# A change to a kernel

A Trainium2 kernel in Tile. Each change is traced through the code before it is run; then its result is given, and at the end why.

## The inputs

From the reference program:

~~~python
D_MODEL = 2048
BATCH = 1
SEQ = 1024
DEPTH = 1
GRID_W = 64
CTX_LEN = 256
N_MOD = 6
ATT_HEADS = 8
ATT_HEAD_DIM = 64
ATT_V_DIM = 2 * ATT_HEAD_DIM
QK_WIDTH = ATT_HEADS * 2 * ATT_HEAD_DIM
ATT_WIDTH = ATT_HEADS * ATT_V_DIM
Q_BLOCK = 128
ROPE_BASE = 10000.0
AXIS_ROT = ATT_HEAD_DIM // 2
POOL_WINDOWS = (2, 4, 8, 16)
POOL_GROUPS = len(POOL_WINDOWS)
POOL_WIDTH = D_MODEL // 4
POOL_GROUP_DIM = POOL_WIDTH // POOL_GROUPS
CONV_WIDTH = D_MODEL // 4
CONV_K = 3
MIX_WIDTH = ATT_WIDTH + POOL_WIDTH + CONV_WIDTH
IN_WIDTH = 2 * QK_WIDTH + ATT_WIDTH + POOL_WIDTH + 3 * CONV_WIDTH
SPLIT_POINTS = (QK_WIDTH, 2 * QK_WIDTH, 2 * QK_WIDTH + ATT_WIDTH,
                2 * QK_WIDTH + ATT_WIDTH + POOL_WIDTH,
                2 * QK_WIDTH + ATT_WIDTH + POOL_WIDTH + CONV_WIDTH,
                2 * QK_WIDTH + ATT_WIDTH + POOL_WIDTH + 2 * CONV_WIDTH)
N_EXPERTS = 16
EXPERT_FF = 1024
CAP_FACTOR = 2
EPS = 1e-6
kernel_name = 'hybrid_parallel_group_dit_block'
def setup_inputs(seed: int = 0) -> dict:
    key = jax.random.key(seed)
    ks = jax.random.split(key, 24)
    nrm = lambda k, s: jax.random.normal(k, s, jnp.float32)
    D, L = D_MODEL, DEPTH
    return {
        'x': nrm(ks[0], (BATCH, SEQ, D)),
        'c': nrm(ks[1], (BATCH, D)),
        'ctx': nrm(ks[2], (BATCH, CTX_LEN, D)),
        'c_ctx': nrm(ks[3], (D,)),
        'w_ada': nrm(ks[4], (L, D, N_MOD * D)) * (0.5 * D ** -0.5),
        'b_ada': nrm(ks[5], (L, N_MOD * D)) * 0.02,
        'norm1_g': 1.0 + 0.02 * nrm(ks[6], (L, D)),
        'norm2_g': 1.0 + 0.02 * nrm(ks[7], (L, D)),
        'w_in': nrm(ks[8], (L, D, IN_WIDTH)) * D ** -0.5,
        'w_out': nrm(ks[9], (L, MIX_WIDTH, D)) * MIX_WIDTH ** -0.5,
        'lambda_q1': 0.1 * nrm(ks[10], (L, ATT_HEAD_DIM)),
        'lambda_k1': 0.1 * nrm(ks[11], (L, ATT_HEAD_DIM)),
        'lambda_q2': 0.1 * nrm(ks[12], (L, ATT_HEAD_DIM)),
        'lambda_k2': 0.1 * nrm(ks[13], (L, ATT_HEAD_DIM)),
        'subln_g': 1.0 + 0.02 * nrm(ks[14], (L, ATT_V_DIM)),
        'pool_w': nrm(ks[15], (L, POOL_GROUPS, POOL_GROUP_DIM, POOL_GROUP_DIM)) * POOL_GROUP_DIM ** -0.5,
        'pool_scale': 1.0 + 0.1 * nrm(ks[16], (L, POOL_WIDTH)),
        'conv_w': nrm(ks[17], (L, CONV_K, CONV_WIDTH)) * CONV_K ** -0.5,
        'w_router': nrm(ks[18], (L, D, N_EXPERTS)) * D ** -0.5,
        'w_gate': nrm(ks[19], (L, N_EXPERTS, D, EXPERT_FF)) * D ** -0.5,
        'w_up': nrm(ks[20], (L, N_EXPERTS, D, EXPERT_FF)) * D ** -0.5,
        'w_down': nrm(ks[21], (L, N_EXPERTS, EXPERT_FF, D)) * EXPERT_FF ** -0.5,
        'final_g': 1.0 + 0.02 * nrm(ks[22], (D,)),
    }
def setup_inputs(seed=0):
    import zlib
    import numpy as np
    out = dict(_drawn_inputs(seed))
    spreads = {}
    factors = {'norm1_g': 6.595,
     'norm2_g': 28.19,
     'lambda_q1': 200.0,
     'lambda_k1': 2.9,
     'lambda_q2': 47.152,
     'lambda_k2': 25.696,
     'subln_g': 174.259,
     'pool_scale': 22.465,
     'final_g': 22.914,
     'ctx': 2.851,
     'c_ctx': 4.211}
    for name, (base, spread) in spreads.items():
        noise = np.random.default_rng([zlib.crc32(name.encode()), seed]).standard_normal(out[name].shape)
        drawn = base * np.exp(spread * noise) if base else spread * noise
        out[name] = __import__('jax').numpy.asarray(drawn.astype(out[name].dtype))
    for name, factor in factors.items():
        out[name] = (out[name] * factor).astype(out[name].dtype)
    return out
~~~

## The kernel

This version passes the check below. Parts that the changes do not touch are left out, as marked.

~~~python
from contextlib import ExitStack
import numpy as np
import concourse.bass as bass
import concourse.tile as tile
from concourse import mybir
from concourse._compat import with_exitstack
F32 = mybir.dt.float32
F32R = mybir.dt.float32r
BF16 = mybir.dt.bfloat16
I32 = mybir.dt.int32
U32 = mybir.dt.uint32
AF = mybir.ActivationFunctionType
ALU = mybir.AluOpType
AX = mybir.AxisListType.X
PSUM = bass.MemoryType.PSUM
DRAM = bass.MemoryType.DRAM
P = 128
D = 2048
KT = D // P
SEQ = 1024
CTX = 256
NKEY = CTX + SEQ
NA = 768
QB = 256
NQB = SEQ // QB
HEADS = 8
NE = 16
CAP = 128
FF = 1024
NFT = FF // P
EPS = 1e-6
# ... lines 32 to 34 left out
def shape_consts():
    ident = np.eye(P, dtype=np.float32)
    sel = np.zeros((P, 2), np.float32)
    sel16 = np.zeros((P, 16), np.float32)
    for p in range(P):
        if p % 32 < 2:
            sel[p, p % 32] = 1.0
        if p % 32 < 16:
# ... lines 43 to 49 stand in the diff
    ang = np.concatenate([row[:, None] * inv, col[:, None] * inv], axis=1).astype(np.float32)
    c, s = np.cos(ang).T, np.sin(ang).T
    cosT = np.concatenate([c, c, c, c], axis=0)
    sinT = np.concatenate([-s, s, -s, s], axis=0)
    rope = np.stack([cosT, sinT]).astype(np.float32)
    inv_cnt = np.zeros((4, SEQ), np.float32)
    for g, w in enumerate(POOL_WINDOWS):
        lo = np.clip(t - w // 2, 0, SEQ)
        hi = np.clip(t + w - w // 2, 0, SEQ)
        inv_cnt[g] = np.float32(1.0) / (hi - lo).astype(np.float32)
    return np.ascontiguousarray(cst), rope, inv_cnt
def bcast(ap, n=P):
    return bass.AP(tensor=ap.tensor, offset=ap.offset, ap=[[0, n]] + [list(a) for a in ap.ap])
def raw(ap):
    return ap.bitcast(F32)
class Pools:
# ... lines 66 to 68 left out
    def __call__(self, name, bufs=1, side=None, space=None):
# ... lines 70 to 80 left out
    def close(self, *names):
        for n in names:
            self.open.pop(n).__exit__(None, None, None)
# ... lines 84 to 91 left out
def block_kernel(tc, I, out, dbg=None):
    nc = tc.nc
    pe, act, dve, gp, sp = nc.tensor, nc.scalar, nc.vector, nc.gpsimd, nc.sync
    mk = Pools(tc)
    dbg = dbg or {}
    def mm(o, l, r, start=True, stop=True):
        return pe.matmul(o, l, r, start=start, stop=stop, skip_group_check=True)
    dr = mk("dram", space=DRAM)
    kS = [dr.tile([P, 2, NKEY], F32R, name=f"kS{h}") for h in range(HEADS)]
    qS = [dr.tile([P, 2, SEQ], F32R, name=f"qS{h}") for h in range(HEADS)]
    vS = [dr.tile([P, 2, NKEY], F32R, name=f"vS{h}") for h in range(HEADS)]
# ... lines 103 to 118 stand in the diff
    xc_pool = mk("xc", bufs=1, side="left")
    adump = mk("adump", bufs=1, side="left")
    xn_pool = mk("xn", bufs=2, side="left")
    vecs = adump.tile([P, 512], F32, name="vecs", tag="dump")
    va, vb, lam_in = vecs[:, 0:128], vecs[:, 128:256], vecs[:, 256:512].rearrange("p (j n) -> p j n", j=4)
    sp.dma_start(va[0:96], I["b_ada"].rearrange("o (r c) -> (o r) c", c=P))
    sp.dma_start(va[96:112], I["norm1_g"].rearrange("o (r c) -> (o r) c", c=P))
    sp.dma_start(va[112:128], I["norm2_g"].rearrange("o (r c) -> (o r) c", c=P))
    sp.dma_start(vb[0:16], I["c"].rearrange("o (r c) -> (o r) c", c=P))
    sp.dma_start(vb[16:32], I["c_ctx"].rearrange("(r c) -> r c", c=P))
    sp.dma_start(vb[32:33], I["subln_g"])
    sp.dma_start(vb[33:37], I["pool_scale"].rearrange("o (r c) -> (o r) c", c=P))
# ... lines 131 to 147 left out
    s0C = cp.tile([P, NQB, HEADS, 2], F32, name="s0C")
    lsm = cp.tile([P, 8], F32, name="lsm")
    def hc_tile(name):
        return hC.tile([P, 4, QB], F32R, name=name, tag="hc")
    ptr = mk("ptr", bufs=2, side="left", space=PSUM)
    def tr_bank(name, pool=None):
        return (pool or ptr).tile([P, 512], F32, name=name, tag="tr")
# ... lines 155 to 175 left out
    def ada_block(m, j):
        pm = pada.tile([P, 512], F32, name="ada_ps", tag="ada")
        for hb in range(2):
            c0 = m * D + j * 512 + hb * 256
            for u in range(4):
                pool = adap if ada_n[0] % 3 == 0 else ada2[0]
                ada_n[0] += 1
                wt = pool.tile([P, 4, 256], F32, name="ada_w", tag="ada_w")
                sp.dma_start(wt, w_ada[u * 512:(u + 1) * 512, c0:c0 + 256].rearrange("(k p) n -> p k n", p=P))
                for g in range(4):
                    mm(pm[32 * g:32 * g + 32, hb * 256:hb * 256 + 256], st[:, 4 * u + g, :], wt[:, g, :],
                       start=(u == 0), stop=(u == 3))
        sb = adump.tile([P, 512], F32, name="ada_s", tag="dump")
        act.copy(sb, pm)
        pc = pada.tile([P, 512], F32, name="ada_pc", tag="ada")
        for q in range(4):
            mm(pc[:, 2 * q:2 * q + 2], sb[:, q * P:(q + 1) * P], sel2)
        v = pc[:, 0:8].rearrange("p (q s) -> p s q", s=2)
        ks = slice(4 * j, 4 * j + 4)
        bc = b_col[:, m * KT + 4 * j:m * KT + 4 * j + 4]
        dve.tensor_tensor(mods[:, m, ks], v[:, 0, :], bc, op=ALU.add)
        dve.tensor_tensor(modc[:, m, ks], v[:, 1, :], bc, op=ALU.add)
        if m == 1:
# ... lines 199 to 205 stand in the diff
            if k == 0:
                dve.tensor_scalar(a, wt, st[:, k, 0:1], None, op0=ALU.mult)
            else:
                dve.scalar_tensor_tensor(a, wt, st[:, k, 0:1], a, op0=ALU.mult, op1=ALU.add)
        pc = pada.tile([P, 512], F32, name="ada_pc", tag="ada")
        for q in range(8):
            mm(pc[:, q:q + 1], a[:, q * P:(q + 1) * P], onec)
# ... lines 213 to 229 stand in the diff
        xt = pool.tile([P, D], F32, name=name, tag="xn")
        sp.dma_start(xt, src)
        dump = [adump.tile([P, D // 2], BF16, name="dump", tag="dump") for _ in range(2)]
        rms_stats(xt, j, dump)
        dve.tensor_scalar(xt, xt, rst[:, j:j + 1], None, op0=ALU.mult)
        return xt
    for i in range(8):
        src = I["x"][0, i * P:(i + 1) * P] if i < 6 else I["ctx"][0, (i - 6) * P:(i - 5) * P]
        xt = norm_tile(xn_pool, src, i, "xt")
        for g in range(4):
            t = pga.tile([P, 512], F32, name="trx", tag="gx1")
            for q in range(4):
# ... lines 242 to 251 stand in the diff
    mk.close("xn")
    ada2 = [mk("ada2", bufs=4, side="left")]
    hx = [None] * KT
    hc = [None] * 4
    def modulate(j):
        ch, cl = hc_tile(f"hch{j}"), hc_tile(f"hcl{j}")
        hc[j] = (ch, cl)
        for q in range(4):
            k = 4 * j + q
            hi = ring.tile([P, NA], F32R, name=f"hxh{k}")
            lo = ring.tile([P, NA], F32R, name=f"hxl{k}")
            hx[k] = (hi, lo)
# ... lines 264 to 277 left out
    class ChunkA:
        def __init__(self, off, with_ctx):
            self.off, self.with_ctx = off, with_ctx
            self.x1 = pga.tile([P, 512], F32, name="g_x1", tag="gx1")
# ... lines 282 to 284 left out
        def step(self, k):
            if k // 8 not in self.u:
                self.u[k // 8] = w_unit(w_in, k // 8 * 8, self.off, wA, 2, 2, dve)
            s = self.u[k // 8]
            hi, lo = hx[k]
            ch, cl = hc[k // 4]
            fl = lambda first, last: dict(start=(k == 0 and first), stop=(k == KT - 1 and last))
            for wl, hh, hcx, first, last in ((0, hi, ch, True, False), (0, lo, cl, False, False), (1, hi, ch, False, True)):
                w = s[:, wl, k % 8, :]
                mm(self.x1, w, hh[:, 0:512], **fl(first, last))
                mm(self.x2, w, hh[:, 512:NA], **fl(first, last))
# ... lines 296 to 304 stand in the diff
                c.step(4 * j + q)
    mk.close("ada2", "adump", "xc")
    ev = mk("ev", bufs=1, side="left")
    cosA = ev.tile([P, NA], F32, name="cosA")
    sinA = ev.tile([P, NA], F32, name="sinA")
    sp.dma_start(cosA, I["rope"][0, :, 0:NA])
    sp.dma_start(sinA, I["rope"][1, :, 0:NA])
    def hl_store(src, n, scale, dst, pool, bufs):
        p = pool.tile([P, 2, 512], F32R, name="e_hl", tag="e_hl", bufs=bufs)
        act.activation(p[:, 0, :n], src, AF.Copy, scale=scale)
        if scale == 1.0:
            dve.tensor_tensor(p[:, 1, :n], src, raw(p[:, 0, :n]), op=ALU.subtract)
        else:
# ... lines 318 to 324 stand in the diff
            act.copy(sw[32 * b:32 * b + 32, :n], ps[32 * (b ^ 1):32 * (b ^ 1) + 32])
        return r, sw
    def rope_end(r, sw, n, cos, sin, scale, dst, pool, bufs):
        dve.tensor_tensor(r[:, :n], r[:, :n], cos, op=ALU.mult)
        gp.tensor_tensor(sw[:, :n], sw[:, :n], sin, op=ALU.mult)
        dve.tensor_tensor(r[:, :n], r[:, :n], sw[:, :n], op=ALU.add)
        hl_store(r[:, :n], n, scale, dst, pool, bufs)
    later = []
    def run_later(keep=0):
        while len(later) > keep:
            later.pop(0)()
    def evac_k(h, ps, n, tok0, cos, sin, pool, bufs):
        r, sw = rope_start(ps, n, pool, bufs)
        later.append(lambda: rope_end(r, sw, n, cos, sin, 1.0, kS[h][:, :, CTX + tok0:CTX + tok0 + n], pool, bufs))
    def evac_q(h, ps, n, tok0, cos, sin, pool, bufs):
# ... lines 340 to 353 stand in the diff
        evac_k(h, c.x1, 512, 0, cosA[:, 0:512], sinA[:, 0:512], ev, 1)
        evac_k(h, c.x2, 256, 512, cosA[:, 512:NA], sinA[:, 512:NA], ev, 1)
        hl_store(c.c, CTX, 1.0, kS[h][:, :, 0:CTX], ev, 1)
    def finish_v(c, h):
        evac_v(h, c.c, CTX, 0, ev, 1)
        evac_v(h, c.x1, 512, CTX, ev, 1)
        evac_v(h, c.x2, 256, CTX + 512, ev, 1)
    def run_chunk(off, with_ctx):
        c = ChunkA(off, with_ctx)
        for k in range(KT):
# ... lines 364 to 376 left out
    for h in range(HEADS):
# ... lines 378 to 380 left out
    xb_pool = mk("xb", bufs=1, side="left")
    hb = []
    def prep_b():
        for j in range(4):
            hb.append((hc_tile(f"hbh{j}"), hc_tile(f"hbl{j}")))
# ... lines 386 to 392 stand in the diff
            for j in range(4):
                t = tr_bank("trb")
                for q in range(4):
                    k = 4 * j + q
                    pe.transpose(t[:, q * P:(q + 1) * P], xt[:, k * P:(k + 1) * P], ident)
                hi, lo = hb[j]
                for q in range(4):
                    k = 4 * j + q
                    tq = t[:, q * P:(q + 1) * P]
                    act.activation(hi[:, q, cs], tq, AF.Identity, bias=mods[:, 0, k:k + 1], scale=a_x[:, k:k + 1])
                    sc = xb_pool.tile([P, P], F32, name="xb_t", tag="xb_t", bufs=2)
                    dve.tensor_scalar(sc, tq, a_x[:, k:k + 1], mods[:, 0, k:k + 1], op0=ALU.mult, op1=ALU.add)
# ... lines 405 to 438 left out
    wB = mk("wB", bufs=1, side="left")
    evB = mk("evB", bufs=1, side="left")
    pgm = mk("pgm", bufs=1, side="left", space=PSUM)
    gm = pgm.tile([P, 512], F32, name="gm")
    psc = mk("psc", bufs=1, side="right", space=PSUM)
    sc = psc.tile([P, 2 * NKEY], F32, name="sc")
    ksp = mk("ksp", bufs=3, side="right")
    vsp = mk("vsp", bufs=1, side="right")
    qsp = mk("qsp", bufs=2, side="right")
    ep = mk("ep", bufs=2, side="right")
    wtp = mk("wtp", bufs=1, side="right")
# ... lines 450 to 456 stand in the diff
        jobs.append((order, parts, finish, start, hook))
        unit_list.extend((wap, c0, u) for u in order)
    def next_unit():
        i = pos["unit"]
        pos["unit"] += 1
        for j in range(i, min(i + LOOK, len(unit_list))):
            if j not in unit_tiles:
                wap, c0, u = unit_list[j]
                unit_tiles[j] = w_unit(wap, u * 8, c0, wB, 4, 4, gp)
        return unit_tiles.pop(i)
# ... lines 467 to 475 stand in the diff
            for kk in range(8):
                k = u * 8 + kk
                hi, lo = parts()[k // 4]
                for wl, hh in ((0, hi), (0, lo), (1, hi)):
                    mm(o, s[:, wl, kk, :], hh[:, k % 4, :], start=(n == 0), stop=(n == 3 * KT - 1))
                    n += 1
                if hook and kk % 4 == 3:
                    hook()
                yield
        finish(o)
    def run_due(everything=False):
        while due and (everything or due[0][0] <= pos["tick"]):
            due.pop(0)[1]()
# ... lines 489 to 499 stand in the diff
            else:
                try:
                    next(pos["gen"])
                except StopIteration:
# ... lines 504 to 509 stand in the diff
    sp.dma_start(sinB, I["rope"][1, :, NA:SEQ])
    class EvB:
        def tile(self, shape, dt, name, tag, bufs):
            return evB.tile([P, 2, QB] if len(shape) == 3 else [P, QB], dt, name=name, tag=tag, bufs=bufs)
    evb = EvB()
    NB = SEQ - NA
    def parts_b():
        return hb
    def b_k(h, ps):
        r, sw = rope_start(ps, NB, evb, 1)
        after(8, lambda: rope_end(r, sw, NB, cosB, sinB, 1.0, kS[h][:, :, CTX + NA:NKEY], evb, 1))
    def b_v(h, ps):
        r = evb.tile([P, 512], F32, name="e_raw", tag="e_raw", bufs=3)
# ... lines 523 to 532 left out
    def b_p(g, ps):
        evac_plain(ps, NB, pS[g][:, NA:SEQ], evb)
    def b_gb(g, ps):
        evac_plain(ps, NB, gbS[g][:, NA:SEQ], evb)
    gcr_b = {}
    def b_gc(g, ps):
        gcr_b[g] = evB.tile([P, QB], F32, name="gcrb", tag="gcrb")
        act.copy(gcr_b[g], ps)
    def b_x(g, ps):
        r = gcr_b.pop(g)
        dve.tensor_tensor(r, r, ps, op=ALU.mult)
# ... lines 544 to 550 stand in the diff
    WP = QB + 2 * HALO
    def pool_load(g, b):
        t0 = b * QB
        x = evB.tile([P, WP], F32, name="pl_x", tag="pl_x", bufs=3)
        a, e = max(t0 - HALO, 0), min(t0 + QB + HALO, SEQ)
        if a > t0 - HALO:
            gp.memset(x[:, 0:HALO], 0.0)
        if e < t0 + QB + HALO:
            gp.memset(x[:, WP - HALO:WP], 0.0)
# ... lines 560 to 563 left out
    def pool_block(g, b, x, cn):
        w = POOL_WINDOWS[g]
        y = evB.tile([P, WP], F32, name="pl_y", tag="pl_y", bufs=3)
        gp.tensor_tensor(y[:, 1:WP], x[:, 0:WP - 1], x[:, 1:WP], op=ALU.add)
        lo, hi, sh = 1, WP, 1
        while 2 * sh < w:
            y2 = evB.tile([P, WP], F32, name="pl_y", tag="pl_y", bufs=3)
            gp.tensor_tensor(y2[:, lo + sh:hi - sh], y[:, lo:hi - 2 * sh], y[:, lo + 2 * sh:hi], op=ALU.add)
            lo, hi, sh, y = lo + sh, hi - sh, 2 * sh, y2
        m = y[:, HALO:HALO + QB]
        gp.tensor_tensor(m, m, cn, op=ALU.mult)
        gp.tensor_tensor(m, m, x[:, HALO:HALO + QB], op=ALU.subtract)
        def rest():
            t = tr_bank("trp")
# ... lines 578 to 584 stand in the diff
        W = QB + 2
        z = evB.tile([P, W], F32, name="cv_z", tag="pl_x", bufs=3)
        a, e = max(t0 - 1, 0), min(t0 + QB + 1, SEQ)
        if a > t0 - 1:
            gp.memset(z[:, 0:1], 0.0)
        if e < t0 + QB + 1:
            gp.memset(z[:, W - 1:W], 0.0)
# ... lines 592 to 595 left out
    def conv_block(g, b, z, gb):
        y = evB.tile([P, QB], F32, name="e_out", tag="e_out", bufs=2)
        act.activation(y, z[:, 0:QB], AF.Copy, scale=cw_col[:, g:g + 1])
# ... lines 599 to 605 stand in the diff
    steps += [(h, 3, qt) for h in range(HEADS) for qt in range(2)]
    NS = len(steps)
    visit = [(h, b == 3) for h, b, qt in steps]
    K_, V_, Q_, E_, W_ = {}, {}, {}, {}, {}
    def load_k(v, m):
        k = ksp.tile([P, 2, NKEY], F32R, name="ks", tag="ks")
        for half in range(2):
            gp.dma_start(k[64 * half:64 * half + 64], kS[v[0]][64 * m:64 * m + 64])
# ... lines 614 to 623 left out
    def score(i, m):
        h, b, qt = steps[i]
# ... lines 626 to 634 left out
        dve.tensor_reduce(nm, s, axis=AX, op=ALU.max, negate=True)
# ... lines 636 to 642 left out
    def combine(i):
        h, b, qt = steps[i]
# ... lines 645 to 650 left out
    def turn(i, gi):
        h, b, qt = steps[i]
# ... lines 653 to 660 left out
        hi, lo = (w[:, :, qt * P:(qt + 1) * P] for w in W_[h, b][gi])
        act.copy(hi, tv)
        dve.tensor_tensor(lo, tv, raw(hi), op=ALU.subtract)
    def value(i):
        h, b, qt = steps[i]
# ... lines 666 to 669 left out
        for gi, (a, e) in enumerate(GROUPS):
            for k in range(a, e):
                hi, lo = wt[gi][0][:, k - a, :], wt[gi][1][:, k - a, :]
                for vv, ww in ((vh, hi), (vh, lo), (vl, hi)):
                    mm(o, vv[:, k, :], ww, start=(n == 0), stop=(n == 29))
                    n += 1
        at = asm.tile([P, QB], F32, name="at", tag="at")
        act.copy(at, o)
        sp.dma_start(mixS[b][h], at)
        sq = asm.tile([P, QB], F32, name="sq", tag="sq", bufs=1)
        dve.tensor_scalar(sq, at, 2.0 ** -40, 2.0 ** 37, op0=ALU.mult, op1=ALU.min)
        dve.scalar_tensor_tensor(sq, sq, -(2.0 ** 37), sq, op0=ALU.max, op1=ALU.mult)
        def rest():
            t = tr_bank("trs")
            mm(t[0:1, 0:QB], onec, sq)
# ... lines 685 to 690 stand in the diff
        run_due(True)
        mk.close("evB")
        pm["mxp"] = mk("mxp", bufs=1, side="left")
# ... lines 694 to 763 stand in the diff
        ys[f % 2] = y
        if f % 2 == 1:
            pair = (ys.pop(0), ys.pop(1))
            after(6, lambda: out_rows(b, f, pair))
    def out_rows(b, f, pair):
        t = tr_bank("tro").rearrange("p (q f n) -> p q f n", q=2, f=2)
        for qt in range(2):
# ... lines 771 to 785 stand in the diff
    pcj = [[(b_p, OFF_P, g), (b_gb, OFF_GB, g), (b_gc, OFF_GC, g), (b_x, OFF_X, g)] for g in range(4)]
# ... lines 787 to 798 stand in the diff
                    start=(lambda b=b, f=f: out_start(b, f)),
                    hook=mix_hook(b + 1) if f == KT - 1 and b < NQB - 1 else None)
    FIRST = 4 * (KT + 1)
    RATE = [8.5 if i % 2 == 0 else 17.0 for i in range(47)] + [35.0 if i % 2 == 0 else 45.0 for i in range(NS - 47)]
    with tc.manual_schedule(engines={pe.engine}):
        fill(FIRST)
# ... lines 805 to 809 left out
        load_q(*steps[0][:2])
        score(0, 0)
        fill(4)
# ... lines 813 to 827 stand in the diff
            new2 = i + 2 < NS and visit[i + 2] != visit[i + 1]
            if new2:
                load_k(visit[i + 2], 0)
                load_v(visit[i + 2], 0)
            if nxt:
                score(nxt, 0)
# ... lines 834 to 874 stand in the diff
    rowf = rowS.rearrange("(m k) n -> m (k n)", m=3)
    sp.dma_start(S2, bcast(rowf[0]))
    sp.dma_start(G2, bcast(rowf[1]))
    wr = ln.tile([P, KT, 32], F32, name="wr")
# ... lines 879 to 884 stand in the diff
            j = 10 + 2 * b + qt
            rows = slice(b * QB + qt * P, b * QB + (qt + 1) * P)
            if tiles is None:
                x1 = ln.tile([P, D], F32, name="x1r", tag="x1", bufs=2)
                sp.dma_start(x1, acc[rows])
            else:
                x1 = tiles[qt]
            h2 = ln.tile([P, D], F32, name="h2", tag="h2", bufs=2)
            rms_stats(x1, j, [h2])
            dve.scalar_tensor_tensor(h2, x1, rst[:, j:j + 1], G2, op0=ALU.mult, op1=ALU.mult)
# ... lines 895 to 928 stand in the diff
    er = mk("er", bufs=6, side="left")
    es_ = mk("es", bufs=3, side="left")
    ln2(3, x1t[3])
    units = []
    for e in range(NE):
        for k in range(KT // 2):
            units.append((e, "g", k))
            units.append((e, "u", k))
        for half in range(2):
            for k in range(4):
                units.append((e, "d", (half, k)))
    def unit_src(u):
        e, kind, k = u
        if kind == "d":
            half, kk = k
# ... lines 944 to 952 left out
    def split(i):
        if i < len(units) and i not in splits:
# ... lines 955 to 957 left out
            act.copy(s[:, 0], r)
            if i % 3 == 2:
                gp.tensor_tensor(s[:, 1], r, raw(s[:, 0]), op=ALU.subtract)
            else:
                dve.tensor_tensor(s[:, 1], r, raw(s[:, 0]), op=ALU.subtract)
            splits[i] = s
    for i in range(3):
# ... lines 965 to 997 stand in the diff
    pdn = mk("pdn", bufs=1, side="left", space=PSUM)
    pet = mk("pet", bufs=2, side="left", space=PSUM)
    M5 = ex.tile([P, D], F32, name="M5")
    sp.dma_start(M5, bcast(rowf[2]))
    FG = ex.tile([P, D], F32, name="FG")
    sp.dma_start(FG, bcast(I["final_g"]))
    def gather(e):
        xg = ex.tile([P, D], F32, name="xg", tag="xg", bufs=1)
        gp.indirect_dma_start(out=xg, out_offset=None, in_=h2S,
                              in_offset=bass.IndirectOffsetOnAxis(ap=idxT[:, e:e + 1], axis=0))
# ... lines 1008 to 1022 left out
    for e in range(NE):
# ... lines 1024 to 1056 left out
        last = e == NE - 1
# ... lines 1058 to 1061 left out
        for half in range(2):
# ... lines 1063 to 1113 left out
~~~

## The check

Each version is built for the chip and then run in the instruction-level simulator with its race detector on. The run must end, and the outputs must be finite and agree with the reference within bounds. A version can fail by a data race, a semaphore race, a deadlock, NaN or inf, wrong values, a read of memory that it has not written, or a refusal by the build. The simulator fills memory that was never written with NaN and refuses most reads of bytes that still belong to an earlier tile. Tile gives a tile its slot at its first write; tiles of one tag take their slots in the order in which the code first writes them, while other ready work may be reordered; a deadlock over slots is found when the kernel is built.

## Change 1, to the kernel above

~~~diff
--- before.py
+++ after.py
@@ -43,7 +43,7 @@
             sel16[p, p % 32] = 1.0
     ones = np.ones((P, 1), np.float32)
     mhalf = np.full((P, 16), -0.5, np.float32)
-    cst = np.concatenate([ident, sel, sel16, ones, mhalf], axis=1)
+    cst = np.concatenate([ident, sel, sel16, ones, mhalf, ident[::-1]], axis=1)
     t = np.arange(SEQ)
     row, col = (t // 64).astype(np.float32), (t % 64).astype(np.float32)
     inv = (np.float32(1.0) / (np.float32(10000.0) ** (np.arange(0, 32, 2, dtype=np.float32) / np.float32(32)))).astype(np.float32)
@@ -103,16 +103,18 @@
     pS = [dr.tile([P, SEQ], F32, name=f"pS{g}") for g in range(4)]
     gbS = [dr.tile([P, SEQ], F32, name=f"gbS{g}") for g in range(4)]
     zS = [dr.tile([P, SEQ], F32, name=f"zS{g}") for g in range(4)]
-    mixS = [dr.tile([KT, P, QB], F32, name=f"mixS{b}") for b in range(NQB)]
+    mixS = [dr.tile([HEADS, P, QB], F32, name=f"mixS{b}") for b in range(NQB)]
+    mixP = [dr.tile([P, 2, 8, QB], F32R, name=f"mixP{b}") for b in range(NQB)]
     ssS = [dr.tile([HEADS, QB], F32, name=f"ssS{b}") for b in range(NQB)]
     sclS = [dr.tile([HEADS * 2, P], F32, name=f"sclS{b}") for b in range(NQB)]
     rowS = dr.tile([48, P], F32, name="rowS")
     acc = dr.tile([SEQ, D], F32, name="acc")
     h2S = dr.tile([SEQ, D], F32, name="h2S")
     cp = mk("const", side="left")
-    cst = cp.tile([P, 163], F32, name="cst")
+    cst = cp.tile([P, 291], F32, name="cst")
     sp.dma_start(cst, I["cst"])
     ident, sel2, sel16, onec, mhalf = cst[:, 0:128], cst[:, 128:130], cst[:, 130:146], cst[:, 146:147], cst[:, 147:163]
+    anti = cst[:, 163:291]
     hC = mk("hC", bufs=8, side="left")
     wA = mk("wA", bufs=1, side="left")
     adap = mk("adap", bufs=2, side="left")
@@ -199,7 +201,7 @@
             dve.scalar_tensor_tensor(a_x[:, ks], mods[:, 1, ks], 1.0, g1_col[:, ks], op0=ALU.add, op1=ALU.mult)
             dve.scalar_tensor_tensor(a_c[:, ks], modc[:, 1, ks], 1.0, g1_col[:, ks], op0=ALU.add, op1=ALU.mult)
     def ada_late(m, j):
-        a = adap.tile([P, 1024], F32, name="ada_a", tag="ada_a", bufs=1)
+        a = ev.tile([P, 1024], F32, name="ada_a", tag="ada_a", bufs=1)
         for k in range(KT):
             wt = adap.tile([P, 1024], F32, name="ada_w", tag="ada_w")
             sp.dma_start(wt, w_ada[k * P:(k + 1) * P, m * D + j * 1024:m * D + (j + 1) * 1024])
@@ -213,17 +215,18 @@
         ks = slice(8 * j, 8 * j + 8)
         dve.tensor_tensor(mods[:, m, ks], pc[:, 0:8], b_col[:, m * KT + 8 * j:m * KT + 8 * j + 8], op=ALU.add)
     hA = mk("hA", bufs=1, side="right")
-    ring = hA.ring(99 * 1024)
+    ring = hA.ring(102 * 1024)
     xcT = xc_pool.tile([P, KT, CTX], F32, name="xcT")
-    xT = [ring.tile([P, NA], F32, name=f"xT{k}") for k in range(KT)]
+    xT2 = [ring.tile([P, 2, NA], F32, name=f"xT{k}") for k in range(KT // 2)]
+    xT = [xT2[k // 2][:, k % 2] for k in range(KT)]
     rst = cp.tile([P, 24], F32, name="rst")
-    ssq = cp.tile([P, 48], F32, name="ssq")
+    ssq = cp.tile([P, 96], F32, name="ssq")
     def rms_stats(xt, j, dump):
         n = D // len(dump)
         for i, d in enumerate(dump):
             act.activation(d, xt[:, i * n:(i + 1) * n], AF.Square, accum_out=ssq[:, j + 24 * i:j + 24 * i + 1])
-        if len(dump) > 1:
-            dve.tensor_tensor(ssq[:, j:j + 1], ssq[:, j:j + 1], ssq[:, j + 24:j + 25], op=ALU.add)
+        for i in range(1, len(dump)):
+            dve.tensor_tensor(ssq[:, j:j + 1], ssq[:, j:j + 1], ssq[:, j + 24 * i:j + 24 * i + 1], op=ALU.add)
         dve.tensor_scalar(ssq[:, j:j + 1], ssq[:, j:j + 1], 1.0 / D, EPS, op0=ALU.mult, op1=ALU.add)
         gp.tensor_tensor(rst[:, j:j + 1], ssq[:, j:j + 1], mhalf[:, 0:1], op=ALU.pow)
     def norm_tile(pool, src, j, name):
@@ -242,10 +245,10 @@
                 k = 4 * g + q
                 pe.transpose(t[:, q * P:(q + 1) * P], xt[:, k * P:(k + 1) * P], ident)
             if i < 6:
-                for q in range(4):
-                    k = 4 * g + q
+                for q in range(2):
                     eng = act.copy if q % 2 == 0 else dve.tensor_copy
-                    eng(xT[k][:, i * P:(i + 1) * P], t[:, q * P:(q + 1) * P])
+                    eng(xT2[2 * g + q][:, :, i * P:(i + 1) * P],
+                        t[:, 2 * q * P:2 * (q + 1) * P].rearrange("p (k n) -> p k n", n=P))
             else:
                 eng = act.copy if g % 2 == 0 else dve.tensor_copy
                 eng(xcT[:, 4 * g:4 * g + 4, (i - 6) * P:(i - 5) * P], t.rearrange("p (k n) -> p k n", n=P))
@@ -296,9 +299,12 @@
                 if self.with_ctx:
                     mm(self.c, w, hcx[:, k % 4, :], **fl(first, last))
     kcs = [ChunkA(OFF_K + h * P, True) for h in range(2)]
+    ada_block(0, 0)
+    ada_block(1, 0)
     for j in range(4):
-        ada_block(0, j)
-        ada_block(1, j)
+        if j < 3:
+            ada_block(0, j + 1)
+            ada_block(1, j + 1)
         modulate(j)
         for c in kcs:
             for q in range(4):
@@ -318,7 +324,7 @@
             dve.scalar_tensor_tensor(p[:, 1, :n], src, scale, raw(p[:, 0, :n]), op0=ALU.mult, op1=ALU.subtract)
         sp.dma_start(raw(dst), raw(p[:, :, :n]))
     def rope_start(ps, n, pool, bufs):
-        r = pool.tile([P, 512], F32, name="e_raw", tag="e_raw", bufs=3)
+        r = pool.tile([P, 512], F32, name="e_raw", tag="e_raw", bufs=2 if pool is ev else 3)
         act.copy(r[:, :n], ps)
         sw = pool.tile([P, 512], F32, name="e_sw", tag="e_sw", bufs=2)
         for b in range(4):
@@ -340,14 +346,14 @@
         r, sw = rope_start(ps, n, pool, bufs)
         later.append(lambda: rope_end(r, sw, n, cos, sin, 0.125, qS[h][:, :, tok0:tok0 + n], pool, bufs))
     def evac_v(h, ps, n, key0, pool, bufs):
-        r = pool.tile([P, 512], F32, name="e_raw", tag="e_raw", bufs=3)
+        r = pool.tile([P, 512], F32, name="e_raw", tag="e_raw", bufs=2 if pool is ev else 3)
         act.copy(r[:, :n], ps)
         t = tr_bank("trV")
         for q in range(n // P):
             pe.transpose(t[:, q * P:(q + 1) * P], r[:, q * P:(q + 1) * P], ident)
         hl_store(t[:, :n], n, 1.0, vS[h][:, :, key0:key0 + n], pool, bufs)
     def evac_plain(ps, n, dst, pool):
-        r = pool.tile([P, 512], F32, name="e_raw", tag="e_raw", bufs=3)
+        r = pool.tile([P, 512], F32, name="e_raw", tag="e_raw", bufs=2 if pool is ev else 3)
         act.copy(r[:, :n], ps)
         sp.dma_start(dst, r[:, :n])
     def finish_k(c, h):
@@ -386,7 +392,7 @@
         for i in range(2):
             xt = xb_pool.tile([P, D], F32, name="xt_b", tag="xn")
             sp.dma_start(xt, I["x"][0, NA + i * P:NA + (i + 1) * P])
-            dump = [xb_pool.tile([P, D // 2], BF16, name="dump_b", tag="dump") for _ in range(2)]
+            dump = [xb_pool.tile([P, D // 4], BF16, name="dump_b", tag="dump") for _ in range(4)]
             rms_stats(xt, 8 + i, dump)
             dve.tensor_scalar(xt, xt, rst[:, 8 + i:9 + i], None, op0=ALU.mult)
             cs = slice(i * P, (i + 1) * P)
@@ -450,7 +456,7 @@
     wring = wtp.ring(24 * 1024)
     asm = mk("asm", bufs=2, side="right")
     jobs, unit_list, unit_tiles = [], [], {}
-    pos = {"job": 0, "unit": 0, "tick": 0, "gen": None, "half": 0}
+    pos = {"job": 0, "unit": 0, "tick": 0, "gen": None, "half": 0, "pool": None}
     due = []
     LOOK = 3
     def add_job(wap, c0, order, parts, finish, start=None, hook=None):
@@ -467,9 +473,12 @@
     def gemm256(order, parts, finish, start, hook):
         if start:
             start()
-        half = pos["half"]
-        pos["half"] = 1 - half
-        o = gm[:, half * QB:(half + 1) * QB]
+        if pos["pool"]:
+            o = pos["pool"].tile([P, 512], F32, name="gm2", tag="gm2")[:, 0:QB]
+        else:
+            half = pos["half"]
+            pos["half"] = 1 - half
+            o = gm[:, half * QB:(half + 1) * QB]
         n = 0
         for u in order:
             s = next_unit()
@@ -489,11 +498,11 @@
     def after(n, f):
         due.append((pos["tick"] + n, f))
         due.sort(key=lambda d: d[0])
-    def fill(n):
-        for _ in range(n):
+    def fill(n, to_end=False):
+        for done in range(n):
             if pos["gen"] is None:
                 if pos["job"] == len(jobs):
-                    break
+                    return n
                 pos["gen"] = gemm256(*jobs[pos["job"]])
                 pos["job"] += 1
                 next(pos["gen"])
@@ -504,6 +513,9 @@
                     pos["gen"] = None
             pos["tick"] += 1
             run_due()
+            if to_end and pos["gen"] is None:
+                return done + 1
+        return n
     cosB = evB.tile([P, QB], F32, name="cosB")
     sinB = evB.tile([P, QB], F32, name="sinB")
     sp.dma_start(cosB, I["rope"][0, :, NA:SEQ])
@@ -544,7 +556,7 @@
         sp.dma_start(zS[g][:, NA:SEQ], r)
         for b in range(NQB):
             for f in (pool_load, conv_load):
-                after(16 * b + (6 if f is pool_load else 14), (lambda f=f, b=b: after(12, f(g, b))))
+                after(12 * b + (4 if f is pool_load else 10), (lambda f=f, b=b: after(8, f(g, b))))
     pw = evB.tile([P, 4, P], F32, name="pw")
     sp.dma_start(pw, I["pool_w"][0].rearrange("g c d -> c g d"))
     HALO = 8
@@ -578,7 +590,7 @@
             mm(t[:, 0:QB], pw[:, g], m)
             o = evB.tile([P, QB], F32, name="e_out", tag="e_out", bufs=2)
             act.activation(o, t[:, 0:QB], AF.Copy, scale=psc_col[:, g:g + 1])
-            sp.dma_start(mixS[b][8 + g], o)
+            hl_store(o, QB, 1.0, mixP[b][:, :, g, :], evb, 1)
         after(12, rest)
     def conv_load(g, b):
         t0 = b * QB
@@ -599,7 +611,7 @@
         dve.scalar_tensor_tensor(y, z[:, 1:1 + QB], cw_col[:, 4 + g:5 + g], y, op0=ALU.mult, op1=ALU.add)
         dve.scalar_tensor_tensor(y, z[:, 2:2 + QB], cw_col[:, 8 + g:9 + g], y, op0=ALU.mult, op1=ALU.add)
         gp.tensor_tensor(y, y, gb, op=ALU.mult)
-        sp.dma_start(mixS[b][12 + g], y)
+        hl_store(y, QB, 1.0, mixP[b][:, :, 4 + g, :], evb, 1)
     CH = (((0, 512), (512, 1024), (1024, 1280)), ((256, 768), (768, 1280), (0, 256)))
     GROUPS = ((0, 4), (4, 8), (8, 10))
     steps = [(h, b, qt) for h in range(HEADS) for b in range(3) for qt in range(2)]
@@ -685,6 +697,8 @@
             row = asm.tile([1, QB], F32, name="ssrow", tag="ssrow", bufs=1)
             dve.tensor_copy(row, t[0:1, 0:QB])
             sp.dma_start(ssS[b][h:h + 1], row)
+            if h == HEADS - 1:
+                norm_scales(b)
         after(8, rest)
     pm = {}
     def close_b():
@@ -694,70 +708,78 @@
     w_out = I["w_out"][0]
     mix_parts = {}
     def norm_scales(b):
-        sm = pm["mxp"].tile([P, 6, 16], F32, name="nsm", tag="nsm", bufs=1)
+        sm = cp.tile([P, 5, 16], F32, name="nsm", tag="nsm")
         ss, r0, msk, v, rs = (sm[:, i] for i in range(5))
         ss3 = ss.rearrange("p (h q) -> p h q", q=2)
         with nc.allow_non_contiguous_dma(reason="columns of a small table"):
             for qt in range(2):
                 sp.dma_start(ss3[:, :, qt], ssS[b][:, qt * P:(qt + 1) * P].rearrange("h p -> p h"))
-        dve.reciprocal(r0, s0C[:, b].rearrange("p h q -> p (h q)"))
-        dve.tensor_tensor(ss, ss, r0, op=ALU.mult)
-        dve.tensor_tensor(ss, ss, r0, op=ALU.mult)
-        dve.tensor_scalar(msk, ss, 2.0 ** 48, None, op0=ALU.is_lt)
-        dve.tensor_scalar(v, ss, 2.0 ** 47, None, op0=ALU.min)
-        dve.tensor_scalar(v, v, 2.0 ** 73, EPS, op0=ALU.mult, op1=ALU.add)
-        gp.tensor_tensor(rs, v, mhalf, op=ALU.pow)
-        dve.tensor_tensor(rs, rs, msk, op=ALU.mult)
-        dve.tensor_tensor(rs, rs, r0, op=ALU.mult)
-        t = tr_bank("trn")
-        pe.transpose(t[0:16, 0:P], rs, ident)
-        row = pm["mxp"].tile([16, P], F32, name="nrow", tag="nrow", bufs=1)
-        dve.tensor_copy(row, t[0:16, 0:P])
-        sp.dma_start(sclS[b], row)
+        def scales():
+            dve.reciprocal(r0, s0C[:, b].rearrange("p h q -> p (h q)"))
+            dve.tensor_tensor(ss, ss, r0, op=ALU.mult)
+            dve.tensor_tensor(ss, ss, r0, op=ALU.mult)
+            dve.tensor_scalar(msk, ss, 2.0 ** 48, None, op0=ALU.is_lt)
+            dve.tensor_scalar(v, ss, 2.0 ** 47, None, op0=ALU.min)
+            dve.tensor_scalar(v, v, 2.0 ** 73, EPS, op0=ALU.mult, op1=ALU.add)
+            gp.tensor_tensor(rs, v, mhalf, op=ALU.pow)
+            after(24, rows)
+        def rows():
+            dve.tensor_tensor(rs, rs, msk, op=ALU.mult)
+            dve.tensor_tensor(rs, rs, r0, op=ALU.mult)
+            after(6, turned)
+        def turned():
+            t = tr_bank("trn")
+            pe.transpose(t[0:16, 0:P], rs, ident)
+            row = cp.tile([16, P], F32, name="nrow", tag="nrow")
+            dve.tensor_copy(row, t[0:16, 0:P])
+            sp.dma_start(sclS[b], row)
+        after(16, scales)
     def load_scale(b, j):
         bc = pm["mxp"].tile([P, 4, QB], F32, name="nbc", tag="nbc", bufs=1)
         sp.dma_start(bc.rearrange("p h n -> p (h n)"), bcast(sclS[b][8 * j:8 * j + 8].rearrange("a n -> (a n)")))
         return bc
     MIX_ORDER = (2, 3, 0, 1)
-    def mix_hook(b):
+    def mix_hook(b, last=4):
         seen = []
         def hook():
             j = MIX_ORDER[len(seen)]
             if not seen:
                 mix_parts[b] = [None] * 4
-            if j == 0:
-                norm_scales(b)
-            mix_parts[b][j] = split_mix(b, j, load_scale(b, j) if j < 2 else None)
+            if len(seen) < last:
+                mix_parts[b][j] = split_mix(b, j)
             seen.append(j)
         return hook
-    def split_mix(b, j, bc):
-        r = pm["mxp"].tile([P, 4, QB], F32, name="mraw", tag="mraw", bufs=1)
-        sp.dma_start(r, mixS[b][4 * j:4 * j + 4].rearrange("k p n -> p k n"))
-        if bc is not None:
+    def split_mix(b, j):
+        hi, lo = hc_tile(f"mxh{b}_{j}"), hc_tile(f"mxl{b}_{j}")
+        if j >= 2:
+            gp.dma_start(hi, mixP[b][:, 0, 4 * j - 8:4 * j - 4, :])
+            gp.dma_start(lo, mixP[b][:, 1, 4 * j - 8:4 * j - 4, :])
+        else:
+            bc = load_scale(b, j)
+            r = pm["mxp"].tile([P, 4, QB], F32, name="mraw", tag="mraw", bufs=2)
+            sp.dma_start(r, mixS[b][4 * j:4 * j + 4].rearrange("k p n -> p k n"))
             dve.scalar_tensor_tensor(r, r, sg_col, bc, op0=ALU.mult, op1=ALU.mult)
-        hi, lo = hc_tile(f"mxh{b}_{j}"), hc_tile(f"mxl{b}_{j}")
-        act.copy(hi, r)
-        dve.tensor_tensor(lo, r, raw(hi), op=ALU.subtract)
+            act.copy(hi, r)
+            dve.tensor_tensor(lo, r, raw(hi), op=ALU.subtract)
         return hi, lo
     x1t = {}
     ys = {}
     def out_start(b, f):
         if b == 0 and f == 0:
             close_b()
-            hook = mix_hook(0)
-            for _ in range(4):
-                hook()
+            for j in (0, 1):
+                mix_parts[0][j] = split_mix(0, j)
         if b == 3 and f == 0:
             x1t[b] = []
             for qt in range(2):
                 x1 = pm["ln"].tile([P, D], F32, name="x1", tag="x1q", bufs=2)
                 sp.dma_start(x1, I["x"][0, b * QB + qt * P:b * QB + (qt + 1) * P])
                 x1t[b].append(x1)
-        elif b < 3 and f % 4 == 0:
+        elif b < 3 and f % 2 == 0:
             for qt in range(2):
-                x1 = pm["mxp"].tile([P, 512], F32, name="x1", tag="x1", bufs=4)
-                sp.dma_start(x1, I["x"][0, b * QB + qt * P:b * QB + (qt + 1) * P, f * P:(f + 4) * P])
-                x1t[b, f // 4, qt] = x1
+                x1 = pm["mxp"].tile([P, 256], F32, name="x1", tag="x1", bufs=4)
+                sp.dma_start(x1, I["x"][0, b * QB + qt * P:b * QB + (qt + 1) * P, f * P:(f + 2) * P])
+                x1t[b, f // 2, qt] = x1
     def out_finish(b, f, ps):
         y = pm["mxp"].tile([P, QB], F32, name="oy", tag="oy", bufs=4)
         act.activation(y, ps, AF.Copy, scale=mods[:, 2, f:f + 1])
@@ -771,15 +793,15 @@
             for i in range(2):
                 pe.transpose(t[:, qt, i, :], pair[i][:, qt * P:(qt + 1) * P], ident)
         for qt in range(2):
-            x1 = x1t[b][qt] if b == 3 else x1t[b, f // 4, qt]
-            fo = f if b == 3 else f % 4
+            x1 = x1t[b][qt] if b == 3 else x1t[b, f // 2, qt]
+            fo = f if b == 3 else 1
             xs = x1[:, (fo - 1) * P:(fo + 1) * P]
             dve.tensor_tensor(xs, xs, t[:, qt].rearrange("p f n -> p (f n)"), op=ALU.add)
             rows = slice(b * QB + qt * P, b * QB + (qt + 1) * P)
             if b == 3 and f == KT - 1:
                 sp.dma_start(acc[rows], x1)
-            elif b < 3 and f % 4 == 3:
-                sp.dma_start(acc[rows, (f - 3) * P:(f + 1) * P], x1)
+            elif b < 3:
+                sp.dma_start(acc[rows, (f - 1) * P:(f + 1) * P], x1)
     def job_b(f, off, i, hook=None):
         add_job(w_in, off + i * P, (0, 1), parts_b, lambda ps: f(i, ps), hook=hook)
     kv_jobs = [[(b_k, OFF_K, h), (b_v, OFF_V, h)] for h in range(HEADS)]
@@ -787,12 +809,12 @@
     pc = sum(pcj, [])
     qj = [(b_q, OFF_Q, h) for h in range(HEADS)]
     seq = kv_jobs[0] + kv_jobs[1]
-    seq += kv_jobs[2] + kv_jobs[3] + qj[0:5]
-    seq += kv_jobs[4] + kv_jobs[5] + pc[0:5]
-    seq += kv_jobs[6] + kv_jobs[7] + pc[5:10]
-    seq += pc[10:16] + qj[5:8]
+    seq += kv_jobs[2] + kv_jobs[3] + pc[0:5]
+    seq += kv_jobs[4] + kv_jobs[5] + pc[5:10]
+    seq += kv_jobs[6] + kv_jobs[7] + pc[10:16]
+    seq += qj
     for n, (f, off, i) in enumerate(seq):
-        job_b(f, off, i)
+        job_b(f, off, i, mix_hook(0, 2) if n == len(seq) - 1 else None)
     for b in range(NQB):
         for f in range(KT):
             add_job(w_out, f * P, (1, 0), (lambda b=b: mix_parts[b]), (lambda ps, b=b, f=f: out_finish(b, f, ps)),
@@ -813,15 +835,15 @@
         score(0, 1)
         fill(4)
         combine(0)
-        owed = 0.0
+        want = [0.0]
         waiting = None
         for i in range(NS):
             h, b, qt = steps[i]
-            owed += RATE[i]
-            def part(x):
-                global_n = int(owed * x)
-                fill(global_n)
-                return global_n
+            owed = RATE[i]
+            def part(x, last=False):
+                want[0] += owed * x
+                n = max(int(want[0]), 0)
+                want[0] -= fill(n, True)
             nxt = i + 1 if i + 1 < NS else None
             if i + 2 < NS and steps[i + 2][2] == 0:
                 load_q(*steps[i + 2][:2])
@@ -834,41 +856,40 @@
                 if new2:
                     load_k(visit[i + 2], 1)
             if waiting is not None:
-                used = part(0.1)
+                part(0.1)
                 value(waiting)
                 if visit[waiting] != visit[i]:
                     load_v(visit[i], 1)
                 waiting = None
                 turn(i, 0)
-                used += part(0.25)
+                part(0.25)
                 if nxt:
                     score(nxt, 1)
                 turn(i, 1)
-                used += part(0.4)
+                part(0.4)
                 turn(i, 2)
             else:
-                used = part(0.1)
+                part(0.1)
                 turn(i, 0)
-                used += part(0.15)
+                part(0.15)
                 turn(i, 1)
-                used += part(0.2)
+                part(0.2)
                 if nxt:
                     score(nxt, 1)
-                used += part(0.3)
+                part(0.3)
                 turn(i, 2)
             if nxt:
                 combine(nxt)
             E_.pop((i, 0))
             if qt == 1:
                 waiting = i
-            rem = int(owed) - used
-            fill(rem)
-            owed -= used + rem
+            part(0.25)
         value(waiting)
         run_due(True)
     mk.close("asm", "wtp", "ep", "qsp", "vsp", "ksp", "psc")
     ln = mk("ln", bufs=1, side="right")
     pl = mk("pl", bufs=1, side="right", space=PSUM)
+    pos["pool"] = mk("pg2", bufs=2, side="right", space=PSUM)
     tk = mk("tk", bufs=1, side="right")
     G2 = ln.tile([P, D], F32, name="G2")
     S2 = ln.tile([P, D], F32, name="S2")
@@ -879,6 +900,9 @@
     dve.memset(wr, 0.0)
     sp.dma_start(wr[:, :, 0:NE], I["w_router"][0].rearrange("(k p) e -> p k e", p=P))
     affT = tk.tile([NE, SEQ], F32, name="affT")
+    vals = [tk.tile([NE, CAP], F32, name=f"vals{i}") for i in range(2)]
+    idxf = [tk.tile([NE, CAP], F32, name=f"idxf{i}") for i in range(2)]
+    idxu = tk.tile([NE, CAP], U32, name="idxu")
     def ln2(b, tiles):
         h2T = ln.tile([P, KT, QB], F32, name="h2T", tag="h2T", bufs=1)
         for qt in range(2):
@@ -895,34 +919,49 @@
             dve.tensor_tensor(h2, h2, S2, op=ALU.add)
             sp.dma_start(h2S[rows], h2)
             for g in range(4):
-                t = pl.tile([P, 512], F32, name="trh", tag="tr", bufs=3)
+                t = pl.tile([P, 512], F32, name="trh", tag="tr", bufs=2)
                 for q in range(4):
                     k = 4 * g + q
                     pe.transpose(t[:, q * P:(q + 1) * P], h2[:, k * P:(k + 1) * P], ident)
                 eng = act.copy if g % 2 == 0 else dve.tensor_copy
                 eng(h2T[:, 4 * g:4 * g + 4, qt * P:(qt + 1) * P], t.rearrange("p (k n) -> p k n", n=P))
-        rl = pl.tile([P, 512], F32, name="rl", tag="rl", bufs=2)
+        rl = pl.tile([P, 512], F32, name="rl", tag="rl", bufs=1)
         for u in range(4):
             for g in range(4):
                 mm(rl[32 * g:32 * g + 32, 0:QB], wr[:, 4 * u + g, :], h2T[:, 4 * u + g, :], start=(u == 0), stop=(u == 3))
         lg = ln.tile([P, QB], F32, name="lg", tag="lg", bufs=1)
         act.copy(lg, rl[:, 0:QB])
         for qt in range(2):
-            r2 = pl.tile([P, 512], F32, name="rl2", tag="rl", bufs=2)
+            r2 = pl.tile([P, 512], F32, name="rl2", tag="rl", bufs=1)
             mm(r2[:, 0:NE], lg[:, qt * P:(qt + 1) * P], sel16)
             sm = ln.tile([P, 20], F32, name="rsm", tag="rsm", bufs=2)
             dve.tensor_reduce(sm[:, 16:17], r2[:, 0:NE], axis=AX, op=ALU.max, negate=True)
             act.activation(sm[:, 0:NE], r2[:, 0:NE], AF.Exp, bias=sm[:, 16:17], scale=1.0, accum_out=sm[:, 17:18])
             dve.reciprocal(sm[:, 18:19], sm[:, 17:18])
             dve.tensor_scalar(sm[:, 0:NE], sm[:, 0:NE], sm[:, 18:19], None, op0=ALU.mult)
-            r3 = pl.tile([P, 512], F32, name="rl3", tag="rl", bufs=2)
+            r3 = pl.tile([P, 512], F32, name="rl3", tag="rl", bufs=1)
             pe.transpose(r3[0:NE, 0:P], sm[:, 0:NE], ident)
             c0 = b * QB + qt * P
             dve.tensor_copy(affT[:, c0:c0 + P], r3[0:NE, 0:P])
     pm["ln"] = ln
-    for i, lim in enumerate((68, 102, 102)):
+    def top(part, a, b):
+        work = tk.tile([NE, NA], F32, name="work", tag="work")[:, 0:b - a]
+        src = affT[:, a:b]
+        for r in range(CAP // 8):
+            v8 = vals[part][:, 8 * r:8 * r + 8]
+            dve.max(v8, src)
+            dve.max_index(idxu[:, 8 * r:8 * r + 8], v8, src)
+            if r < CAP // 8 - 1:
+                dve.match_replace(work, v8, src, -1.0)
+            src = work
+            yield
+        dve.tensor_scalar(idxf[part], idxu, float(a), None, op0=ALU.add)
+        yield
+    for i, lim in enumerate((10, 60, 80)):
         fill(lim)
         ln2(i, None)
+    for _ in top(0, 0, NA):
+        fill(14)
     fill(10 ** 6)
     run_due(True)
     mk.close("mxp", "wB", "hC")
@@ -965,33 +1004,31 @@
         split(i)
     for i in range(3, 3 + PRE):
         fetch(i)
-    work = tk.tile([NE, SEQ], F32, name="work")
-    vals = tk.tile([NE, CAP], F32, name="vals")
-    idxu = tk.tile([NE, CAP], U32, name="idxu")
-    idxf = tk.tile([NE, CAP], F32, name="idxf")
-    src = affT
-    for r in range(CAP // 8):
-        v8 = vals[:, 8 * r:8 * r + 8]
-        dve.max(v8, src)
-        dve.max_index(idxu[:, 8 * r:8 * r + 8], v8, src)
-        if r < CAP // 8 - 1:
-            dve.match_replace(work, v8, src, -1.0)
-        src = work
-    dve.tensor_copy(idxf, idxu)
+    for _ in top(1, NA, SEQ):
+        pass
     gT = cp.tile([P, NE], F32, name="gT")
     idxT = cp.tile([P, NE], I32, name="idxT")
-    t = pl.tile([P, 512], F32, name="trk", tag="rl", bufs=2)
-    pe.transpose(t[:, 0:NE], idxf, ident[0:NE, 0:NE])
-    pe.transpose(t[:, NE:2 * NE], vals, ident[0:NE, 0:NE])
-    dve.tensor_copy(idxT, t[:, 0:NE])
-    dve.tensor_copy(gT, t[:, NE:2 * NE])
+    t = pl.tile([P, 512], F32, name="trk", tag="rl", bufs=1)
+    for i, src in enumerate((vals[0], idxf[0], vals[1], idxf[1])):
+        pe.transpose(t[:, i * NE:(i + 1) * NE], src, ident[0:NE, 0:NE])
+    lst = tk.tile([P, 4 * NE], F32, name="lst")
+    dve.tensor_copy(lst, t[:, 0:4 * NE])
+    t = pl.tile([P, 512], F32, name="trk2", tag="tr", bufs=2)
+    mm(t[:, 0:2 * NE], anti, lst[:, 2 * NE:4 * NE])
+    va, ia, vr, ir = lst[:, 0:NE], lst[:, NE:2 * NE], t[:, 0:NE], t[:, NE:2 * NE]
+    msk = tk.tile([P, NE], F32, name="msk")
+    dve.tensor_tensor(msk, va, vr, op=ALU.is_ge)
+    dve.tensor_tensor(gT, va, vr, op=ALU.max)
+    dve.tensor_tensor(ia, ia, ir, op=ALU.subtract)
+    dve.tensor_tensor(ia, ia, msk, op=ALU.mult)
+    dve.tensor_tensor(idxT, ia, ir, op=ALU.add)
     if "aff" in dbg:
         sp.dma_start(dbg["aff"], affT)
         sp.dma_start(dbg["idx"], idxT)
         sp.dma_start(dbg["gT"], gT)
         sp.dma_start(dbg["mods"], mods)
         sp.dma_start(dbg["neglam"], neglam)
-    mk.close("tk", "ln", "pl")
+    mk.close("tk", "ln", "pg2", "pl")
     mk.close("pgm", "ptr")
     ex = mk("ex", bufs=1, side="right")
     pgu = mk("pgu", bufs=1, side="left", space=PSUM)
~~~

### Trace

1. Hunks in order.
- `cst` gains a reversed identity: 291 columns, `anti = cst[:, 163:291]`.
- `mixS[b]` shrinks to 8 heads. New DRAM `mixP[b]` is `[P, 2, 8, QB]` F32R.
- `ada_a` moves from `adap` to `ev`. The ring grows 99 to 102 KiB. `xT` becomes 8 pair tiles, `ssq` 96 columns.
- Transpose evacuation goes by pairs, and `ada_block` runs one j ahead.
- `e_raw` has 2 buffers in `ev`. `dump_b` becomes 4 quarter pieces.
- `gemm256` may use a PSUM pool `pg2`. `fill` gains `to_end` and a return value.
- Pool and conv delays shorten, and their results go through `hl_store` into `mixP`.
- `norm_scales` becomes a deferred chain with `nsm` and `nrow` in `cp`. `split_mix` and `mix_hook` change; `x1` pieces become 256 wide.
- Job order changes (q jobs last). The pacing uses `want`.
- `pl` banks go 3+2 to 2+1, plus `pg2` 2. Top-k is split in two parts and merged; the limits become `(10, 60, 80)`.

2. Ring. Eight xT pairs take 8 × 6144 = 49152 of 104448 bytes, leaving 55296, which is nine k's of hi+lo. k = 9 wraps onto `xT2[0]`, whose columns k = 0, 1 are already modulated. k = 15 lands on `xT2[6]` (k = 12, 13), also already modulated. The ring's own code is left out, but the order is sound under plain wrapping.

3. `rms_stats` with four pieces at j = 9 touches 9, 33, 57, 81, inside 96. The evacuation `xT2[2 * g + q][:, :, ...]` from `t[:, 2*q*P:...]` puts k = 4g+2q and the next in the right pair. The `dump` list writes one slot in turn and no later code reads it.

4. Is `mixP` written before its hook reads it? The last job of `seq` carries `mix_hook(0, 2)`, and 8 q jobs of 17 ticks stand between it and the last `b_x`. The longest conv delay is 12·3+10+8 = 54 ticks, and pool adds 12 after its block. All four blocks are emitted first. The slices `4*j-8` give 0:4 for j = 2 and 4:8 for j = 3, matching `g` and `4 + g`.

5. Does `hc` deadlock with 8 slots all held by `hb`? The first hook fires after kk = 3 of unit 0, the last reader of `hb[0]` in the last B job; the second after kk = 7, the last reader of `hb[1]`. `out_start` takes the other four after unit 1. Every wait looks back in PE order.

6. `nsm` has one slot, and block 1's DMA can be emitted about 25 ticks after block 0's, before block 0's `turned`. Block 0's remaining reads need nothing of block 1: its PE transpose precedes block 1's, and only PE is manually ordered. The DMA can wait. `close_b` calls `run_due(True)`, whose loop also pops nested entries, so `sclS[0]` is emitted before `load_scale(0, 0)`.

7. PSUM: `ptr` 2, `pgm` 1, `pl` 3, `pg2` 2 make 8 banks. In `ln2`, `rl` is read into `lg` before `rl2` writes; `rl2` is read by the reduce and the Exp before `rl3`. One slot suffices.

8. Merge: both lists descend, and `mm(t, anti, ...)` reverses rows since `anti` is symmetric. max(a_i, b_{127-i}) gives the top 128 of the union. The mask picks the index; integers below 1024 stay exact. Each DVE instruction has at most one PSUM input, as the Trainium skill's PSUM page requires. `top(0, 0, NA)` reads columns 0:768, filled by `ln2(0..2)`.

9. SBUF: `cp` grows 512+192+320+512 = 1536 bytes. `mxp` gains 4096 for `mraw`, loses 4096 for `x1`, and loses 896 for `nsm` and `nrow`. Totals cannot be formed from the printed lines.

10. Pacing: is each `acc` block emitted before `ln2` reads it? `ln2(i, None)` executes `sp.dma_start(x1, acc[rows])`; up to these reads only `out_rows` writes `acc`, and it is deferred by `after(6, ...)`. Code order decides here: Tile cannot make a read wait for a write traced later.

11. Ticks needed. A job has 16 yields plus the StopIteration trip, 17 ticks, agreeing with `FIRST = 4 * (KT + 1)`. `seq` holds 16 + 16 + 8 = 40 jobs. Block 0 ends with job 56 (952), block 1 with 72 (1224), block 2 with 88 (1496). On trip 1496 `pos["tick"]` is 1495, so the last `out_rows(2, 15, ...)` is due at tick 1501.

12. Ticks supplied. Printed before the loop: 68 + 4 + 4 = 76. `RATE`: 24 × 8.5 + 23 × 17 = 595 for 47 steps. Then 17 entries whose local index starts even: 9 × 35 + 8 × 45 = 675. The parts add to 1.0 in each branch (.1+.25+.4+.25 and .1+.15+.2+.3+.25). Total wanted is 76 + 1270 = 1346. `n = max(int(want[0]), 0)` and `want[0] -= fill(n, True)` never exceed what is wanted. A trip stops at a job's end, so some may stay unspent when the loop ends.

13. After the loop: `fill(10)` reaches at most 1356, where `ln2(0)` needs about 958: closed. `fill(60)` reaches at most 1416, `ln2(1)` needs about 1230: closed. `fill(80)` reaches at most 1496, while `ln2(2)` needs 1501. The `run_due(True)` after the loop ran earlier and cannot flush an entry not yet made. The old limits gave 1346 + 272 = 1618, so the old version had ample room.

14. Could other ticks close the gap? Lines 805 to 809, and parts of `turn`, `value`, `score` and `combine`, are left out; a `fill` there would add ticks. Every printed `fill` is counted, and the loop and `ln2` are printed whole.

15. Consequence: in `ln2(2)`, `acc[512:640]` and `acc[640:768]` are read while columns 1792:2048 of those rows have no writer yet in program order. `acc` is a DRAM tile with no other writer traced before this read, so those bytes are NaN fill. `rms_stats`, `h2`, the logits and `affT` are computed from them. The later write would only be ordered after the read.

16. After `ln2(2)`, `top` supplies 17 × 14 ticks and `fill(10 ** 6)` completes the rest, too late for that read. `ln2(3, x1t[3])` uses SBUF tiles after everything is flushed.

17. Weighing: ring, hc slots, `nsm`, PSUM and the merge all close. The one fault found is the shortened limits: at most 1496 ticks against 1501, by the printed lines. The forecast is a read of `acc` columns never written, seen as NaN fill. The remaining doubt is a `fill` in an unprinted line.

Verdict before the run: it reads memory that it has not written, or goes out of bounds (chance of passing: 30 in 100).

### Result

The version produced NaN or inf.

~~~text
NonfiniteError: acc_110 has 32768 nan elements, 12.5%
~~~

## Trying a fix

Steps 10 to 15 found this fault. In `acc_110`, 32768 elements are 128 rows by 256 columns, and 12.5% makes the read 128 by 2048: `acc[rows]` in `ln2(2)`, lacking only the piece of `out_rows(2, 15, ...)`, due at tick 1501. The last limit, 80, must grow.

~~~diff
--- before.py
+++ after.py
@@ -958,5 +958,5 @@
         dve.tensor_scalar(idxf[part], idxu, float(a), None, op0=ALU.add)
         yield
-    for i, lim in enumerate((10, 60, 80)):
+    for i, lim in enumerate((10, 60, 120)):
         fill(lim)
         ln2(i, None)
~~~

In the last steps no part wants more than 14 ticks against a job of 17, so about 14 stay unspent and the loop reaches at least 1332. With 190 more, `ln2(2)` starts at 1522 or later, past 1501. `out_start(3, 0)` now comes before `ln2(2)`, as under the old limits, and its `x1q` tiles have their own slots. The merge of the two lists is still unproven by a run, which is the main remaining risk. Chance of passing: 86 in 100.

The patched version passed the check.

The run confirms that 40 more ticks close the gap, and the merge now passes too; no hunk was run alone, nor was the patched version run on a chip. It cures the fault and keeps all else of the change, but `ln2(2)` is called 40 ticks later. One sentence before the run is false: from step 48 on the even steps have rate 45 and take the branch with `part(0.4)`, so a part can want 18 ticks, not 14 at most. By the printed lines the last part stops at a job's end, tick 1343, with 3 ticks unspent. So `ln2(2)` started at 1493 before the patch and starts at 1533 after it, and the conclusion of the try holds. "The last limit, 80, must grow" is too narrow: a larger 10 or 60, or a fill that goes on until `out_rows(2, 15, ...)` has run, would serve. The order still hangs on the tick count.

## Why change 1 failed

The deciding rule is the order of tracing, as step 10 says: a read depends only on writes traced before it, so Tile orders the late write behind it. Before the change, the limits `(68, 102, 102)` added 272 ticks after the loop, and nothing else held `ln2(2, None)` back.

A chip would be harmed too (not run): whatever bytes `acc` held would enter `rms_stats`, the router and `h2S`.

The trace in hindsight. Steps 10 to 15 decided it, and the runs bear them out. One count is false: step 4 put 8 q jobs between the last `b_x` and the job that carries `mix_hook(0, 2)`, but that job is itself the eighth, so 7 stand between, 119 ticks. The longest delay, 12·3+4+8+12 = 60 ticks for pool, still fits, so the step's conclusion holds.

Step 14 rested on left-out lines that might have held another `fill`; the result settles that nothing there closed the gap. Step 2 left the ring's own code unread and step 9 could form no SBUF total; the patched version, which keeps both, settles those as far as the check goes. The trace named no second fault, and the patched version showed none. The report is NaN met in `acc`, as the closing step said.

To carry over. When a change retunes tick budgets that decide when deferred stores are emitted, add up the ticks supplied before each reader and compare them with the last store's due tick, its `after` delay included. A read traced first gets no dependency on a store traced later.
